# A change to a kernel

A Trainium2 kernel in raw Bass. Each change is traced through the code before it is run; then its result is given, and at the end why.

## The inputs

From the reference program:

~~~python
D_MODEL = 1024
BATCH = 1
SEQ = 512
DEPTH = 2
DEC_BATCH = 8
DEC_SEQ = 4
PAST_LEN = 4096
PAGE_SIZE = 128
N_EVEN = (DEPTH + 1) // 2
N_ODD = DEPTH // 2
N_VMIX = max(N_ODD - 1, 0)
MIX_A = D_MODEL // 2
H_A = 4
DV_A = MIX_A // H_A
DK_A = DV_A // 2
KA_DIM = H_A * DK_A
GK_RANK = 16
GK_NORM = 16.0
MIX_B = D_MODEL - MIX_A
H_B = 4
DV_B = MIX_B // H_B
N_B = 128
KB_DIM = H_B * N_B
SPLIT_SIZES = (KA_DIM, KA_DIM, MIX_A, MIX_A, GK_RANK, KB_DIM, KB_DIM, MIX_B, MIX_B)
IN_EVEN = sum(SPLIT_SIZES)
CHUNK = 64
LB_FLOOR = 1e-20
N_C = 64
H_C = D_MODEL // N_C
D_DECAY_LORA = 64
D_AAA_LORA = 64
D_MV_LORA = 32
D_GATE_LORA = 128
FFN_DIM = -(-8 * D_MODEL // (3 * 256)) * 256
PLE_DIM = 256
RMS_EPS = 1e-6
GN_EPS = 64e-5
kernel_name = 'gla_hgrn2_rwkv7_hybrid_step'
~~~

The reference program's inputs, by name, type and shape:

~~~text
x_prompt: float32 [1, 512, 1024]
x_sample: float32 [8, 4, 1024]
p_prompt: float32 [2, 1, 512, 256]
p_sample: float32 [2, 8, 4, 256]
state_gla: float32 [1, 8, 4, 64, 128]
state_hgrn: float32 [1, 8, 4, 128, 128]
state_rwkv: float32 [1, 8, 16, 64, 64]
state_shift: float32 [1, 8, 1024]
norm_mix: float32 [2, 1024]
norm_ffn: float32 [2, 1024]
norm_ple: float32 [2, 1024]
norm_final: float32 [1024]
w_in_even: float32 [1, 1024, 3600]
w_gk2: float32 [1, 16, 256]
b_gk: float32 [1, 256]
gla_norm: float32 [1, 128]
hgrn_gamma: float32 [1, 512]
hgrn_norm: float32 [1, 128]
w_out_even: float32 [1, 1024, 1024]
rw_mu: float32 [1, 6, 1024]
rw_wr: float32 [1, 1024, 1024]
rw_wk: float32 [1, 1024, 1024]
rw_wv: float32 [1, 1024, 1024]
rw_wo: float32 [1, 1024, 1024]
rw_w0: float32 [1, 1024]
rw_w1: float32 [1, 1024, 64]
rw_w2: float32 [1, 64, 1024]
rw_a0: float32 [1, 1024]
rw_a1: float32 [1, 1024, 64]
rw_a2: float32 [1, 64, 1024]
rw_v0: float32 [0, 1024]
rw_v1: float32 [0, 1024, 32]
rw_v2: float32 [0, 32, 1024]
rw_g1: float32 [1, 1024, 128]
rw_g2: float32 [1, 128, 1024]
rw_kk: float32 [1, 1024]
rw_ka: float32 [1, 1024]
rw_rk: float32 [1, 16, 64]
rw_lnw: float32 [1, 1024]
rw_lnb: float32 [1, 1024]
w_ffn_gate: float32 [2, 1024, 2816]
w_ffn_up: float32 [2, 1024, 2816]
w_ffn_down: float32 [2, 2816, 1024]
w_ple: float32 [2, 256, 1024]
w_ple_gate: float32 [2, 1024, 1024]
~~~

## The kernel

This version passes the check below. Parts that the changes do not touch are left out, as marked.

~~~python
from contextlib import ExitStack
import numpy as np
import concourse.bass as bass
from concourse import mybir
F32 = mybir.dt.float32
F32R = mybir.dt.float32r
ACT = mybir.ActivationFunctionType
ALU = mybir.AluOpType
ds = bass.ds
P = 128
D = 1024
KT = D // P
TP = 512
NB, ST = 8, 4
TS = NB * ST
T = TP + TS
# ... lines 17 to 21 left out
HA, DKA, HB, NBK, DV = 4, 64, 4, 128, 128
KTILES = HA * DKA // P + HB
CE = 64
NCE = TP // CE
# ... lines 26 to 32 left out
class Signal:
    def __init__(self, sem, name, seen, known):
        self.sem, self.name, self.seen, self.known, self.n = sem, name, seen, known, 0
    def done(self, step):
        self.n += 1
        assert (self.name, step) not in self.seen, (self.name, step)
        self.seen[self.name, step] = self.n
        return self.sem, 1
    def loaded(self, step):
        self.n += 16
        self.seen[self.name, step] = self.n
        return self.sem, 16
    def at(self, step):
        if self.known is not None:
            return self.sem, self.known[self.name, step]
        return self.sem, 1
# ... lines 49 to 51 left out
VCOL = {}
# ... lines 53 to 57 left out
def even_tables():
    p, t = np.arange(P)[:, None], np.arange(CE)[None, :]
    s = p % CE
    masks = [s == t]
# ... lines 62 to 68 stand in the diff
    return np.broadcast_to(keep, (P, T))
def odd_tables():
    p, t = np.arange(P)[:, None], np.arange(CO)[None, :]
    s = p % CO
    same_head = p // NC == np.arange(P)[None, :] // NC
# ... lines 74 to 78 left out
    sample = [(s < t) & (s // ST == t // ST), (s <= t) & (s // ST == t // ST)]
# ... lines 80 to 97 left out
TABC = 1104
def trunk(nc, a, o, known, seen, stop=99):
    ctx = ExitStack()
    with ctx:
# ... lines 102 to 105 left out
        class Section:
            def __init__(self, name):
                def signal(by):
                    return Signal(sem(f"{name}_{by}"), f"{name}_{by}", seen, known)
# ... lines 110 to 120 left out
        ones = sb("ones", [P, P])
        vec = sb("vectors", [P, 2, P])
        eps = sb("epsilons", [P, 3])
        eps_rms, eps_gn, bias17 = eps[:, 0:1], eps[:, 1:2], eps[:, 2:3]
        tab = sb("tables", [P, TABC])
# ... lines 126 to 128 left out
        ps = ctx.enter_context(nc.psum_tensor("ps", [P, 8, 512], F32))
        def col(name, i=0):
            half, at, _ = VCOL[name]
            return vec[:, half, at + i:at + i + 1]
# ... lines 133 to 136 left out
        bank_free = [sem("banksA_read"), sem("banksB_read")]
# ... lines 138 to 184 left out
        def each(eng, n, name, body, first=0):
# ... lines 186 to 230 left out
        def unit_products(pe, name, i, s, ready=None, freed=False, between=None):
# ... lines 232 to 235 left out
            pe.wait_ge(bank_free[s], use)
# ... lines 237 to 248 left out
        def pe_stage(pe, name, ready=None, freed=False):
# ... lines 250 to 253 left out
            first = 0
            if ready is not None:
                for s in range(len(units)):
                    unit_products(pe, name, 0, s, ready if s == 0 else None, freed and n == 1)
                first = 1
# ... lines 259 to 263 left out
        def cols(at, *shape):
            n = int(np.prod(shape))
            ap = mix[:, at:at + n]
            if len(shape) == 2:
                return ap.rearrange("p (a b) -> p a b", a=shape[0])
            if len(shape) == 3:
                return ap.rearrange("p (a b c) -> p a b c", a=shape[0], b=shape[1])
            return ap
        xtok = cols(0, 5, D)
        vrow = cols(5 * D, 2, P)
        gate = cols(8 * T, KT, T)
        vT = gate
        qq = cols(16 * T, KTILES, T)
        kk = cols(22 * T, KTILES, T)
        lg = cols(28 * T, KTILES, T)
        vtok = cols(34 * T, 5, D)
        ktok = cols(0, 5, KTILES * P)
        soft = cols(34 * T + 5 * D, KTILES, T)
        pT = cols(34 * T + 5 * D + 5 * KTILES * P, 8, 5, CE)
        qk = cols(0, LEVELS, T)
# ... lines 284 to 306 stand in the diff
            return h - HA + 2, 0, NBK
        heads_of = [[0, 1], [2, 3], [4], [5], [6], [7]]
        jobs = [(kt, h) for kt in range(KTILES) for h in heads_of[kt]]
        E0 = Section("embed")
        x_in = sem("input_loaded")
        def act_embed(act):
            act.dma_start(ident[:, :], a["ident"][:, 0:P]).then_inc(x_in, 16)
# ... lines 314 to 320 stand in the diff
                    shape = a[name].shape
                    flat = a[name]
                    if len(shape) == 1:
                        flat = flat.rearrange("(r c) -> r c", c=P)
# ... lines 325 to 333 left out
        def pe_embed(pe):
            pe.wait_ge(x_in, 16 * 3)
            for j, (tt, k4) in enumerate((t, k) for t in range(5) for k in range(2)):
                n = P if tt < 4 else TS
                if j >= 4:
                    pe.wait_ge(*E0.dve.at(f"x{j - 4}"))
# ... lines 340 to 342 left out
                mm.then_inc(*E0.pe.done(f"x{j}"))
            pe.wait_ge(*E0.dma.at("all"))
            pe.wait_ge(*E0.dve.at("x7"))
            for half, n in ((0, P), (1, 104)):
                mm = pe.transpose(ps[:, 6 + half, 0:n], vrow[0:n, half, :], ident[0:n, 0:n])
            mm.then_inc(*E0.pe.done("vec"))
        def dve_embed(dve):
# ... lines 350 to 352 left out
            for j, (tt, k4) in enumerate((t, k) for t in range(5) for k in range(2)):
                n = P if tt < 4 else TS
                dve.wait_ge(*E0.pe.at(f"x{j}"))
                dve.tensor_copy(hT[:, 4 * k4:4 * k4 + 4, tt * P:tt * P + n],
                                ps[:, 4 + j % 4, 0:4 * n].rearrange("p (k t) -> p k t", k=4)).then_inc(*E0.dve.done(f"x{j}"))
            dve.wait_ge(*E0.pe.at("vec"))
            dve.tensor_copy(vec[:, 0, :], ps[:, 6, 0:P])
            dve.tensor_copy(vec[:, 1, 0:104], ps[:, 7, 0:104]).then_inc(*E0.dve.done("vec"))
            dve.wait_ge(*E0.dve.at("vec"))
# ... lines 362 to 405 left out
        def dve_norm(dve, n):
            s = n.s
            for k in range(KT if n.number is None else 0):
# ... lines 409 to 411 left out
                else:
                    dve.wait_ge(*s.dve.at(f"sum{k - 1}"))
                    dve.tensor_tensor(n.sum, n.sum, n.sq[:, k % 2, :], ALU.add).then_inc(*s.dve.done(f"sum{k}"))
            dve.wait_ge(*s.act.at("rstd"))
# ... lines 416 to 429 left out
        def pool_norm(pool, n):
            if n.out is None:
                pool.wait_ge(*n.s.act.at("rstd"))
# ... lines 433 to 450 left out
        norm0 = Norm("mix0", lambda k: col("norm_mix", k), "f_b")
# ... lines 452 to 454 left out
        E4 = Section("even_chunks")
        E5 = Section("even_gate")
        K40 = float(2.0 ** 40)
        even_units = [(name, i, s, i == stages[name][0] - 1) for name in
                      ("f_b", "gk", "k_a", "q_a", "q_b", "v_a", "i_b", "g_a", "g_b")
                      for i in range(stages[name][0]) for s in range(len(stages[name][1]))]
# ... lines 461 to 466 stand in the diff
                unit_products(pe, name, i, s, tile_ready(norm0) if u == 0 else None, between=between)
                if u == 5:
                    pe.wait_ge(bank_free[0], used["k_a"][0])
                    pe.wait_ge(*E1.dma.at("wgk2"))
# ... lines 471 to 480 left out
        def value_rows(pe, u):
# ... lines 482 to 485 left out
            pe.transpose(ps[0:TS, 2 * s + 1, 0:P], vT[:, t, TP:T], ident[:, :]).then_inc(*E1.pe.done(f"vt{t}"))
        def act_even_in(act):
            act.dma_start(wgk2[0:16, :], a["w_gk2"][0]).then_inc(*E1.dma.loaded("wgk2"))
            decay, exps = act_decay(act), act_scores(act)
            for u, (name, i, s, last) in enumerate(even_units):
                act.wait_ge(mm_ok[s], used[name][s] + i + 1)
                if name == "gk":
                    act.activation(two(lrT)[0:16], out2(s)[0:16], ACT.Copy).then_inc(bank_free[s], 1)
                elif name == "q_b":
                    act.activation(two(qq[:, 2 + 2 * i + s, :]), out2(s), ACT.Copy).then_inc(bank_free[s], 1)
                elif u in value_tile:
                    t = value_tile[u]
                    act.activation(two(vT[:, t, :]), out2(s), ACT.Copy).then_inc(*E1.act.done(f"v{t}"))
                elif name in ("g_a", "g_b"):
                    t = 2 * i + s + (4 if name == "g_b" else 0)
                    act.activation(two(gate[:, t, :]), out2(s), ACT.Copy).then_inc(bank_free[s], 1)
                ahead(act_head, act, name, s, i, last)
                if u in (1, 3, 6, 7, 10, 12, 13, 14):
                    next(decay)
                if u in value_tile:
# ... lines 506 to 513 stand in the diff
                    for kt in range(3 * (u - 27), 3 * (u - 27) + 3):
                        act_ends(act, kt)
        def dve_even_in(dve):
            decay, factor = dve_decay(dve), dve_factors(dve)
            for u, (name, i, s, last) in enumerate(even_units):
                if name in ("f_b", "k_a", "q_a"):
                    dve.wait_ge(mm_ok[s], used[name][s] + i + 1)
                if name == "f_b":
                    dve.tensor_copy(two(lg[:, 2 + 2 * i + s, :]), out2(s)).then_inc(bank_free[s], 1)
                if name == "k_a":
                    dve.tensor_copy(two(kk[:, s, :]), out2(s)).then_inc(bank_free[s], 1)
                if name == "q_a":
                    dve.tensor_scalar(two(qq[:, s, :]), out2(s), DKA ** -0.5, None, ALU.mult).then_inc(bank_free[s], 1)
                ahead(dve_rest, dve, name, s, i, last)
                if u == 5:
                    dve.wait_ge(*E1.pe.at("gk2"))
                    for k in range(2):
                        dve.tensor_scalar(two(lg[:, k, :]), ps[:, 4 + 2 * k:6 + 2 * k, 0:TH], col("b_gk", k), None,
                                          ALU.add).then_inc(*E1.dve.done(f"z{k}"))
# ... lines 533 to 663 left out
        def dve_factors(dve):
            for s in range(2):
                dve.wait_ge(bank_free[s], used["q_b"][s])
            for n, (kt, level) in enumerate(steps):
# ... lines 668 to 672 left out
                if kt > 0:
                    dve.wait_ge(*E3.pe.at(f"g{heads_of[kt - 1][-1]}"))
# ... lines 675 to 678 left out
        def masked(dve, j):
            h = jobs[j][1]
            b0 = 4
# ... lines 682 to 684 left out
            for q in range(4):
# ... lines 686 to 688 left out
                if q > 1:
                    dve.wait_ge(*E3.dve.at(f"a{h}_{q - 1}"))
                dve.tensor_tensor(out.rearrange("p (l c t) -> p l c t", l=nl, c=4),
                                  ps[:, b0 + q, 0:nl * 256].rearrange("p (l c t) -> p l c t", l=nl, c=4), m,
                                  ALU.mult).then_inc(*E3.dve.done(f"m{h}_{q}"))
                if q > 0:
                    dve.wait_ge(*E3.dve.at(f"m{h}_{q}"))
                    dve.tensor_tensor(mt[:, 0, 0:nl * 256], mt[:, 0, 0:nl * 256], out, ALU.add).then_inc(
                        *E3.dve.done(f"a{h}_{q}"))
            dve.wait_ge(*E3.dve.at(f"a{h}_3"))
            dve.tensor_tensor(pT[:, h, 0:4, :], mt[:, 0, 0:256].rearrange("p (c t) -> p c t", c=4),
                              mt[:, 0, 256:512].rearrange("p (c t) -> p c t", c=4), ALU.add).then_inc(
                *E3.dve.done(f"p{h}"))
            dve.tensor_tensor(mt[0:TS, 1, 0:96].rearrange("p (l t) -> p l t", l=3),
                              ps[0:TS, b0 + 3, 256:352].rearrange("p (l t) -> p l t", l=3),
                              lvmask[0:TS, 0:3, 0:TS], ALU.mult).then_inc(*E3.dve.done(f"s{h}"))
            dve.wait_ge(*E3.dve.at(f"s{h}"))
# ... lines 706 to 712 stand in the diff
            dve.wait_ge(*E3.act.at(f"eq{kt}"))
            dve.tensor_tensor(kk[:, kt, :], kk[:, kt, :], e, ALU.mult).then_inc(*E3.dve.done(f"kh{kt}"))
            dve.tensor_tensor(qq[:, kt, :], qq[:, kt, :], b, ALU.mult)
            dve.tensor_copy(ebl[:, kt, 0:NCE], b[:, 0:TP].rearrange("p (n c) -> p n c", c=CE)[:, :, CE - 1])
            dve.tensor_copy(ebl[:, kt, NCE:NCE + NB], b[:, TP:T].rearrange("p (n c) -> p n c", c=ST)[:, :, ST - 1]
                            ).then_inc(*E3.dve.done(f"qh{kt}"))
        def act_scores(act):
            for n in range(len(steps)):
                act.wait_ge(*E3.pool.at(f"e{n}"))
                w = span(steps[n][1])
                act.activation(ee[:, n % 2, 0:w], ee[:, n % 2, 0:w], ACT.Exp).then_inc(*E3.act.done(f"e{n}"))
                yield
        def act_ends(act, kt):
            act.wait_ge(*E3.pool.at(f"eh{kt}"))
            act.activation(ee[:, kt % 2, :], ee[:, kt % 2, :], ACT.Exp)
            act.activation(lg[:, kt, :], lg[:, kt, :], ACT.Exp).then_inc(*E3.act.done(f"eq{kt}"))
        def pe_scores(pe, j):
            kt, h = jobs[j]
            _, r0, dk = rows(h)
            b0 = 4
            if j == 0:
                pe.wait_ge(*E1.dve.at("z1"))
                for s in range(2):
                    pe.wait_ge(bank_free[s], used["q_b"][s])
# ... lines 737 to 739 left out
            for level in range(LEVELS + 1):
                left = kk[r0:r0 + dk, kt, :] if level == 0 else qk[r0:r0 + dk, level - 1, :]
                right = qq[r0:r0 + dk, kt, :] if level == 0 else left
                if j > 0 and level % 2 == 0:
                    pe.wait_ge(*E3.dve.at(f"m{jobs[j - 1][1]}_{level // 2}"))
# ... lines 745 to 757 left out
        gla_out, hgrn_out, out_sem = sem("gla_sample_out"), sem("hgrn_sample_out"), sem("outputs_out")
        prompt_out = sem("even_prompt_states_out")
        loads4 = [Signal(sem(f"even_states{i}"), f"even_states{i}", seen, known) for i in range(KTILES)]
        def key_rows_even(pe, j):
            b0 = 4 + 2 * (j % 2)
            pe.wait_ge(*E3.dve.at(f"kh{j}"))
            if j < 2:
                pe.wait_ge(*E3.dve.at(f"ps{HA + HB - 1}"))
            else:
                pe.wait_ge(*E4.act.at(f"kt{j - 2}"))
# ... lines 768 to 778 stand in the diff
            for s in range(2):
                pe.wait_ge(bank_free[s], used["w_out"][s])
            pe.wait_ge(*E4.act.at(f"kt{KTILES - 1}"))
            pe.wait_ge(*E3.dve.at(f"qh{KTILES - 1}"))
            for tt in range(NCE // 2):
                pair = ((2 * tt, 0), (2 * tt + 1, 64))
                def keys_values(c, r, h):
                    kt, r0, dk = rows(h)
                    return pe.matmul(ps[r0:r0 + dk, kv_bank(c, kt), (kt % 4) * DV:(kt % 4 + 1) * DV],
                                     ktok[r:r + CE, tt, kt * P + r0:kt * P + r0 + dk],
                                     vtok[r:r + CE, tt, h * DV:(h + 1) * DV], start=True, stop=True)
                if tt > 0:
                    for c, _ in pair:
                        pe.wait_ge(*E4.dve.at(f"s{c - 2}_{KTILES - 1}"))
# ... lines 793 to 795 left out
                for h in range(4, 8):
                    for c, r in pair:
                        mm = keys_values(c, r, h)
                        if h == 7:
# ... lines 800 to 806 stand in the diff
                                       pT[r:r + CE, h, tt, :], start=h == 0, stop=c == 0, skip_group_check=True)
                        if c == 0 and h == 7:
                            mm.then_inc(*E4.pe.done("o0"))
                def carried(c, h):
                    kt, r0, dk = rows(h)
                    pe.wait_ge(*E4.dve.at(f"s{c - 1}_{kt}"))
                    return pe.matmul(ps[:, o_bank(c), h * CE:(h + 1) * CE], state[c % 3][r0:r0 + dk, kt, :],
                                     qq[r0:r0 + dk, kt, c * CE:(c + 1) * CE], start=False, stop=True,
                                     skip_group_check=True)
# ... lines 816 to 819 left out
                mm.then_inc(*E4.pe.done(f"rows{tt}"))
                pe.wait_ge(*E4.pe.at(f"rows{tt}"))
                for c, h in ((d, 0), (e, 1), (d, 2), (e, 3)):
                    if c > 0:
# ... lines 824 to 871 stand in the diff
            for c in range(NCE):
# ... lines 873 to 878 stand in the diff
                    dst = o["gla_prompt"][0, 0][2 * kt:2 * kt + 2].rearrange("h k v -> (h k) v")
# ... lines 880 to 900 stand in the diff
                    src = ps[:, kv_bank(c, kt), (kt % 4) * DV:(kt % 4 + 1) * DV]
                    dve.wait_ge(*E4.pe.at(f"s{c}"))
                    if c == 0:
                        dve.tensor_copy(state[1][:, kt, :], src).then_inc(*E4.dve.done(f"s{c}_{kt}"))
                        continue
                    dve.wait_ge(*E4.dve.at(f"s{c - 1}_{kt}"))
                    if c > 2:
                        dve.wait_ge(*E4.pe.at(f"o{c - 2}"))
# ... lines 909 to 935 stand in the diff
            def sample_state(name, kt):
                if kt < 2:
                    return [(64 * i, 64, a[name[0]][0][:, 2 * kt + i].rearrange("b k v -> k b v")) for i in range(2)]
                return [(0, P, a[name[1]][0][:, kt - 2].rearrange("b k v -> k b v"))]
            def load(kt):
                parts = sample_state(("state_gla", "state_hgrn"), kt)
                for n, (r0, nr, src) in enumerate(parts):
                    d = pool.dma_start(sst[kt][r0:r0 + nr, :, :], src)
                    d.then_inc(*loads4[kt].loaded(f"ss{kt}"))
            load(0)
            load(1)
            pool.wait_ge(*E3.dve.at(f"ps{HA + HB - 1}"))
# ... lines 948 to 1006 stand in the diff
                pe_stage(pe, name, ready)
            def act_part(act):
                def body(i, last):
                    for s in range(2):
                        act.wait_ge(mm_ok[s], used[name][s] + i + 1)
                        ahead(act_head, act, name, s, i, last)
                        if norm is not None:
                            act.wait_ge(bank_free[s], used[name][s] + i + 1)
                            square(act, norm, s, 2 * i + s)
                each(act, n, name, body)
            def dve_part(dve):
                if norm is not None:
                    clear_sum(dve, norm)
                def body(i, last):
                    for s in range(2):
                        dve.wait_ge(mm_ok[s], used[name][s] + i + 1)
                        h = hT[:, ds(2 * i + s, 1), :].rearrange("p one (h t) -> p (one h) t", h=2)
                        dve.tensor_tensor(h, h, out2(s), ALU.add).then_inc(bank_free[s], 1)
# ... lines 1025 to 1029 left out
        def gate_ready(pe, k):
            pe.wait_ge(*E5.dve.at(f"l{k}"))
# ... lines 1032 to 1260 left out
        def act_mix2(act):
# ... lines 1262 to 1267 left out
            for i in range(KT):
                act.wait_ge(*O0.pe.at(f"w2{i}"))
                b0 = 2 * (i % 2)
# ... lines 1271 to 1317 left out
        def pe_mix(pe):
# ... lines 1319 to 1333 left out
            for i in range(KT):
                b0 = 2 * (i % 2)
# ... lines 1336 to 1773 left out
        def pe_chunk(pe, q, j, preparation):
# ... lines 1775 to 1789 left out
            if n > 0:
# ... lines 1791 to 1801 left out
                for i, p, g in places:
# ... lines 1803 to 1806 left out
                    mm = pe.matmul(ps[64 * g:64 * g + 64, 5 + p, 256 + i * CO:256 + (i + 1) * CO], w, x, start=i == 0, stop=False,
                                   skip_group_check=True)
# ... lines 1809 to 1820 left out
            for i, p, g in places:
                r = slice(64 * p, 64 * p + 64)
                mm = pe.matmul(ps[64 * g:64 * g + 64, 5 + p, 256 + i * CO:256 + (i + 1) * CO], vu[r, j, i, g, :],
                               sc[r, g, 4 * j + i, CO:2 * CO], start=n == 0 and i == 0, stop=True,
                               skip_group_check=True)
# ... lines 1826 to 1832 left out
        def act_chunks_odd(act, q, preparation):
            vu = vus[q % 2]
            for j in chunks_of(q):
# ... lines 1836 to 1841 left out
                act.activation(vu[32:64, j, :, :, :].rearrange("p i g v -> p g i v"),
                               ps[32:64, 3:5, 0:256].rearrange("p g (i v) -> p g i v", i=4), ACT.Copy,
                               scale=-1.0).then_inc(*O2.act.done(f"U{n}"))
# ... lines 1845 to 1883 left out
        def pe_new_states(pe):
# ... lines 1885 to 1895 left out
            for b in range(NB + 1):
                b0 = 2 + 2 * (b % 2)
# ... lines 1898 to 1963 left out
        def act_ogate(act):
# ... lines 1965 to 1977 left out
            for i in range(-1, KT):
                if i + 1 < KT:
# ... lines 1980 to 1984 left out
                    rs = rso[:, (i + 1) % 2, :]
# ... lines 1986 to 2035 left out
        def dve_ogate(dve):
# ... lines 2037 to 2050 left out
            for i in range(KT):
# ... lines 2052 to 2064 left out
                dve.wait_ge(*O3.act.at(f"rs{i}"))
# ... lines 2066 to 2068 left out
                dve.scalar_tensor_tensor(out=y, in0=x, scalar=col("rw_lnb", i), in1=y, op0=ALU.add,
                                         op1=ALU.add).then_inc(*O3.dve.done(f"on{i}"))
# ... lines 2071 to 2082 left out
        def states_out(eng):
            eng.wait_ge(slot_out[0], 16 * (NB // 2 + 1))
            eng.wait_ge(slot_out[1], 16 * (NB // 2))
# ... lines 2086 to 2098 left out
        odd_late += [
            dict(tensor=pe_new_states, scalar=lambda e: [state_rows(e, O2.act, b) for b in range(NB + 1)],
                 vector=dve_new_states, gpsimd=pool_out),
            dict(tensor=pe_ogate, scalar=act_ogate, vector=dve_ogate),
            dict(tensor=out_odd[0], scalar=lambda e: (out_odd[1](e), states_out(e)), vector=out_odd[2]),
# ... lines 2104 to 2106 left out
        todo = [
            dict(sync=lambda e: [sp_stage(e, n) for n in order[:order.index("rw_r")]]),
            dict(vector=first_counts),
            dict(tensor=pe_embed, scalar=act_embed, vector=dve_embed),
            dict(scalar=lambda e: [act_head(e, "f_b", s, 0) for s in range(2)],
                 vector=lambda e: [dve_rest(e, "f_b", s, 0) for s in range(2)]),
# ... lines 2113 to 2119 stand in the diff
            dict(sync=lambda e: [sp_stage(e, n) for n in order[order.index("rw_r"):order.index("rw_o") + 1]]),
        ] + odd_parts + odd_late + [
            dict(sync=lambda e: [sp_stage(e, n) for n in order[order.index("rw_o") + 1:]]),
        ] + tail_parts[1] + [
            norm_part(norm_y), dict(tensor=pe_final, scalar=act_final, gpsimd=pool_final),
        ]
        todo = todo[:stop]
        with nc.Block() as block:
            @block.sync
            def _(sp):
# ... lines 2130 to 2133 left out
            def _(pe):
# ... lines 2135 to 2138 left out
            def _(act):
# ... lines 2140 to 2143 left out
            def _(dve):
# ... lines 2145 to 2148 left out
            def _(pool):
# ... lines 2150 to 2167 left out
    for _ in range(2):
# ... lines 2169 to 2182 left out
~~~

## The check

Each version is built for the chip and then run in the instruction-level simulator with its race detector on. The run must end, and the outputs must be finite and agree with the reference within bounds. A version can fail by a data race, a semaphore race, a deadlock, NaN or inf, wrong values, a read of memory that it has not written, or a refusal by the build. The simulator fills memory that was never written with NaN and refuses most reads of bytes that still belong to an earlier tile. The race detector takes semaphore waits and drains, with what follows from them, as order. Queue order serves between TensorE's matmuls and transposes, except in the row-tile case below; on another engine it does not order a compute instruction's write after an earlier compute instruction's read, whatever the distance. It also counts as data races, when nothing orders them, two engines on one PSUM bank and 32-partition quadrant, reads included; two matmuls from different row tiles of one tiling mode into one bank and quadrant; and two Pool instructions in which different Q7 cores both read or both write the same 16 partitions, the cores being counted from each operand's start partition. A wait on an engine's compute instruction covers its earlier compute instructions. Most reads of SBUF or PSUM bytes last written under another tensor's name are refused, padding included.

## Change 1, to the kernel above

~~~diff
--- before.py
+++ after.py
@@ -62,7 +62,8 @@
     for level in range(1, LEVELS + 1):
         m = 1 << (level - 1)
         masks.append((s // (2 * m) == t // (2 * m)) & (s % (2 * m) < m) & (t % (2 * m) >= m))
-    return np.concatenate(masks + [scan_resets(CE), p // ST == np.arange(NB)[None, :]], 1).astype(np.float32)
+    return np.concatenate(masks + [scan_resets(CE), p % TS // ST == np.arange(NB)[None, :],
+                                   p % TS == np.arange(TS)[None, :]], 1).astype(np.float32)
 def scan_resets(chunk):
     t = np.arange(T)
     keep = np.where(t < TP, t % chunk != 0, t % ST != 0)
@@ -284,23 +285,27 @@
         ee = soft[:, 0:2, :]
         mt = cols(LEVELS * T, 2, 512)
         oT = cols(22 * T, KT, T)
-        sq = cols(34 * T, 2, TP)
-        rstd = cols(34 * T + 2 * TP, 2, TP)
-        sq_s = cols(34 * T + 4 * TP, 8, TS)
-        rstd_s = cols(34 * T + 4 * TP + 8 * TS, 8, TS)
+        factor = cols(34 * T, 8, TP)
+        vtok4 = cols(34 * T + 4 * D, 2, DV)
+        ktok4 = cols(4 * KTILES * P, 2, P)
         lrT = cols(34 * T + 5 * D, T)
         wgk2 = cols(34 * T + 5 * D + 3300, HA * DKA)
         lbs = cols(34 * T + 5 * D + 5 * KTILES * P + 2500, 40)
         alias = nc.alloc_sbuf_tensor_at("even_scratch", [P, 8704], F32, offset=xs_byte)
-        state = [alias[:, at:at + 768].rearrange("p (k v) -> p k v", k=KTILES) for at in (0, 7168, 4864)]
+        state = [alias[:, at:at + 768].rearrange("p (k v) -> p k v", k=KTILES) for at in (0, 7936, 4864)]
         sst = [alias[:, 768:1792], alias[:, 1792:2816]] + [cols(34 * T + 5 * D + i * NB * DV, NB * DV) for i in range(3)]
         sst.append(cols(30 * T, NB * DV))
         sst = [ap.rearrange("p (b v) -> p b v", b=NB) for ap in sst]
         vx = alias[:, 2816:4864].rearrange("p (a b v) -> p a b v", a=2, b=NB)
+        qm = alias[:, 5632:5632 + KTILES * 256 + 32]
+        sq_s = alias[:, 7200:7456].rearrange("p (h t) -> p h t", h=8)
+        rstd_s = alias[:, 7456:7712].rearrange("p (h t) -> p h t", h=8)
+        iv = alias[:, 0:512], alias[:, 7936:8448]
         ebl = cols(34 * T + 5 * D + 3584, 96).rearrange("p (k c) -> p k c", k=KTILES)
         lvmask = tab[:, 0:7 * CE].rearrange("p (l t) -> p l t", l=7)
         resetE = tab[:, 7 * CE:7 * CE + T]
         batE = tab[:, 7 * CE + T:7 * CE + T + NB]
+        same_step = tab[:, 7 * CE + T + NB:7 * CE + T + NB + TS]
         def rows(h):
             if h < HA:
                 return h // 2, 64 * (h % 2), DKA
@@ -314,7 +319,7 @@
             act.dma_start(xtok[:, 0:4, :], a["x_prompt"][0].rearrange("(a p) d -> p a d", p=P)).then_inc(x_in, 16)
             act.dma_start(xtok[0:TS, 4, :], a["x_sample"].rearrange("b t d -> (b t) d")).then_inc(x_in, 16)
             act.dma_start(ones[:, :], a["ident"][:, P:2 * P]).then_inc(*E0.dma.loaded("o"))
-            act.dma_start(tab[:, 0:7 * CE + T + NB], a["even_tables"]).then_inc(*E0.dma.loaded("t"))
+            act.dma_start(tab[:, 0:7 * CE + T + NB + TS], a["even_tables"]).then_inc(*E0.dma.loaded("t"))
             for half, table in enumerate((VEC0, VEC1)):
                 at = 0
                 for name, n in table:
@@ -461,6 +466,8 @@
         value_tile = {u: u - 13 for u in range(13, 21)}
         job_after = {13: 0, 14: 1, 17: 2, 18: 3, 20: 4, 22: 5, 24: 6, 26: 7}
         steps_after = {10: 2, 11: 2, 12: 2, 15: 3, 16: 3, 18: 1, 19: 5, 20: 1, 21: 5, 22: 1, 23: 5, 24: 1, 25: 5}
+        def row_group(h):
+            return 32 * (0, 2, 1, 3, 0, 1, 2, 3)[h]
         def pe_even_in(pe):
             for u, (name, i, s, last) in enumerate(even_units):
                 between = (lambda: value_rows(pe, u - 1)) if u - 1 in value_tile else None
@@ -506,8 +513,8 @@
                     act.wait_ge(*E1.pe.at(f"vt{t}"))
                     act.activation(vtok[:, 0:4, t * P:(t + 1) * P], ps[:, 2 * s, :].rearrange("p (a c) -> p a c", a=4),
                                    ACT.Copy)
-                    act.activation(vtok[0:TS, 4, t * P:(t + 1) * P], ps[0:TS, 2 * s + 1, 0:P], ACT.Copy).then_inc(
-                        bank_free[s], 1)
+                    act.activation(vtok4[row_group(t):row_group(t) + TS, t // 4, :], ps[0:TS, 2 * s + 1, 0:P],
+                                   ACT.Copy).then_inc(bank_free[s], 1)
                 for _ in range(steps_after.get(u, 0)):
                     next(exps)
                 if u >= 27:
@@ -706,7 +713,7 @@
             dve.tensor_tensor(mt[0:TS, 1, 0:32], mt[0:TS, 1, 0:32], mt[0:TS, 1, 32:64], ALU.add).then_inc(
                 *E3.dve.done(f"s2{h}"))
             dve.wait_ge(*E3.dve.at(f"s2{h}"))
-            dve.tensor_tensor(pT[0:TS, h, 4, 0:TS], mt[0:TS, 1, 0:32], mt[0:TS, 1, 64:96], ALU.add).then_inc(
+            dve.tensor_tensor(pT[row_group(h):row_group(h) + TS, h, 4, 0:TS], mt[0:TS, 1, 0:32], mt[0:TS, 1, 64:96], ALU.add).then_inc(
                 *E3.dve.done(f"ps{h}"))
         def dve_ends(dve, kt):
             b, e = lg[:, kt, :], ee[:, kt % 2, :]
@@ -768,11 +775,12 @@
             for c in range(4):
                 pe.transpose(ps[:, b0, c * P:(c + 1) * P], kk[:, j, c * P:(c + 1) * P], ident[:, :])
             pe.transpose(ps[0:TS, b0 + 1, 0:P], kk[:, j, TP:T], ident[:, :]).then_inc(*E4.pe.done(f"kt{j}"))
-        normed_after = {0: (0, 1), 1: (2, 3), 2: (4, 5), 3: (6, 7)}
+        kv_banks = {(0, 0): 1, (1, 0): 2, (0, 1): 5, (1, 1): 6, (2, 0): 4, (3, 0): 0, (4, 0): 1, (5, 0): 2,
+                    (2, 1): 5, (3, 1): 6, (4, 1): 4, (5, 1): 7}
         def kv_bank(c, kt):
             return 4 * (c % 2) + 1 + kt // 4
         def o_bank(c):
-            return 4 * (c % 2) + 3 * (c // 2 % 2)
+            return 4 * (c % 2) + (3 if c >= 2 else 0)
         def pe_chunks(pe):
             for j in range(3, KTILES):
                 key_rows_even(pe, j)
@@ -800,7 +808,7 @@
                             mm.then_inc(*E4.pe.done(f"s{c}"))
                 if tt >= 2:
                     for c, _ in pair:
-                        pe.wait_ge(*E4.act.at(f"o{c - 4}"))
+                        pe.wait_ge(*E4.act.at(f"o{c - 2}"))
                 for h in range(8):
                     for c, r in pair:
                         mm = pe.matmul(ps[:, o_bank(c), h * CE:(h + 1) * CE], vtok[r:r + CE, tt, h * DV:(h + 1) * DV],
@@ -824,48 +832,82 @@
                         mm = carried(c, h)
                         if h >= 2:
                             mm.then_inc(*E4.pe.done(f"o{c}"))
-            pe.wait_ge(*E4.act.at(f"o{NCE - 1}"))
+                if tt == 1:
+                    pe_carried_samples(pe)
+                if tt == 2:
+                    pe_sample_outputs(pe)
             pe.wait_ge(*E4.dve.at(f"s{NCE - 1}_{KTILES - 1}"))
+            for g in range(2):
+                pe_sample_states(pe, (0, 1), g)
+            pe.wait_ge(*E4.act.at("os"))
+            pe.matmul(ps[:, 0, 8 * TS:16 * TS], ones[:, :], sq_s.rearrange("p h t -> p (h t)"), start=True,
+                      stop=True).then_inc(*E5.pe.done("ms"))
+            for c in (NCE - 2, NCE - 1):
+                pe.wait_ge(*E4.act.at(f"o{c}"))
+            pe_norm_sums(pe, 0)
+            pe.wait_ge(*E5.act.at("ms"))
+            for kt in range(2):
+                pe.wait_ge(*E4.dve.at(f"ss{kt}"))
+            pe_sample_states(pe, (2, 3, 4, 5), 0)
+            pe_norm_sums(pe, 4)
+            for kt in range(2, KTILES):
+                pe.wait_ge(*E4.dve.at(f"sa{kt}"))
+            for h in (6, 7):
+                pe.wait_ge(*E5.act.at(f"m{h}"))
+            pe_sample_states(pe, (2, 3, 4, 5), 1)
+        def pe_carried_samples(pe):
+            pe.wait_ge(*E4.pool.at("qm"))
+            for c in range(2):
+                pe.wait_ge(*E4.act.at(f"o{c}"))
             for kt in range(KTILES):
-                b0 = 4 * (kt % 2)
                 pe.wait_ge(*loads4[kt].at(f"ss{kt}"))
-                if kt >= 2:
-                    pe.wait_ge(*E4.dve.at(f"ss{kt - 2}"))
+                for b in range(NB):
+                    for h in heads_of[kt]:
+                        _, r0, dk = rows(h)
+                        g = 32 * (b % 4)
+                        pe.matmul(ps[g:g + TS, 4 * (h % 2), h // 2 * DV:(h // 2 + 1) * DV],
+                                  qm[r0:r0 + dk, kt * 256 + b * TS:kt * 256 + (b + 1) * TS], sst[kt][r0:r0 + dk, b, :],
+                                  start=b < 4, stop=b >= 4, skip_group_check=True)
+                for h in heads_of[kt]:
+                    g = row_group(h)
+                    out = TS * (h // 2)
+                    mm = pe.matmul(ps[out:out + TS, 4 * (h % 2), h // 2 * DV:(h // 2 + 1) * DV], pT[g:g + TS, h, 4, 0:TS],
+                                   vtok4[g:g + TS, h // 4, :], start=False, stop=True, skip_group_check=True)
+                mm.then_inc(*E4.pe.done(f"si{kt}"))
+        def pe_sample_outputs(pe):
+            for h in range(8):
+                pe.wait_ge(*E4.act.at(f"iv{h % 2}" if h else "iv1"))
+                mm = pe.matmul(ps[:, 0, h * TS:(h + 1) * TS], iv[h % 2][:, h // 2 * DV:(h // 2 + 1) * DV], same_step,
+                               start=True, stop=True)
+            mm.then_inc(*E4.pe.done("so"))
+        def pe_sample_states(pe, kts, g):
+            for kt in kts:
                 for h in heads_of[kt]:
                     _, r0, dk = rows(h)
-                    pe.wait_ge(*E4.pool.at(f"vx{h}"))
-                    for g in range(2):
-                        mm = pe.matmul(ps[r0:r0 + dk, b0 + g, :], ktok[0:TS, 4, kt * P + r0:kt * P + r0 + dk],
-                                       vx[0:TS, h % 2, 4 * g:4 * g + 4, :].rearrange("p b v -> p (b v)"), start=True,
-                                       stop=True)
-                    mm.then_inc(*E4.pe.done(f"vx{h}"))
-                for h in heads_of[kt]:
-                    _, r0, dk = rows(h)
-                    if h > 0:
-                        pe.wait_ge(*E4.pe.at(f"so{h - 1}"))
-                    pe.matmul(ps[:, 3, h * TS:(h + 1) * TS], vtok[0:TS, 4, h * DV:(h + 1) * DV], pT[0:TS, h, 4, 0:TS],
-                              start=True, stop=False, skip_group_check=True)
-                    for b in range(NB):
-                        mm = pe.matmul(ps[:, 3, h * TS + b * ST:h * TS + (b + 1) * ST], sst[kt][r0:r0 + dk, b, :],
-                                       qq[r0:r0 + dk, kt, TP + b * ST:TP + (b + 1) * ST], start=False, stop=True,
-                                       skip_group_check=True)
-                    mm.then_inc(*E4.pe.done(f"so{h}"))
-                for h in normed_after.get(kt, ()):
-                    pe_norm_sum(pe, h)
-        def pe_norm_sum(pe, h):
-            pe.wait_ge(*E5.act.at(f"sq{h}"))
-            if h >= 2:
-                pe.wait_ge(*E5.act.at(f"m{h - 2}"))
-            pe.matmul(ps[:, 6 + h % 2, 0:TP], ones[:, :], sq[:, h % 2, :], start=True, stop=True).then_inc(
-                *E5.pe.done(f"m{h}"))
+                    r = row_group(h)
+                    pe.wait_ge(*E4.pool.at(f"vx{h // 4}"))
+                    mm = pe.matmul(ps[r0:r0 + dk, kv_banks[kt, g], :], ktok4[r:r + TS, h // 4, r0:r0 + dk],
+                                   vx[r:r + TS, h // 4, 4 * g:4 * g + 4, :].rearrange("p b v -> p (b v)"), start=True,
+                                   stop=True)
+                mm.then_inc(*E4.pe.done(f"kv{kt}_{g}"))
+        def pe_norm_sums(pe, first):
+            pe.wait_ge(*E5.act.at(f"sq{first}"))
+            for h in range(first, first + 4):
+                if h >= 2:
+                    pe.wait_ge(*E5.act.at(f"m{h - 2}"))
+                pe.matmul(ps[:, 3 + 4 * (h % 2), 0:TP], ones[:, :], factor[:, h, :], start=True, stop=True).then_inc(
+                    *E5.pe.done(f"m{h}"))
         def act_chunks(act):
             for j in range(KTILES):
                 b0 = 4 + 2 * (j % 2)
                 act.wait_ge(*E4.pe.at(f"kt{j}"))
                 act.activation(ktok[:, 0:4, j * P:(j + 1) * P], ps[:, b0, :].rearrange("p (c k) -> p c k", c=4),
                                ACT.Copy)
-                act.activation(ktok[0:TS, 4, j * P:(j + 1) * P], ps[0:TS, b0 + 1, 0:P], ACT.Copy).then_inc(
-                    *E4.act.done(f"kt{j}"))
+                for h in heads_of[j]:
+                    _, r0, dk = rows(h)
+                    mm = act.activation(ktok4[row_group(h):row_group(h) + TS, h // 4, r0:r0 + dk],
+                                        ps[0:TS, b0 + 1, r0:r0 + dk], ACT.Copy)
+                mm.then_inc(*E4.act.done(f"kt{j}"))
             for s in range(2):
                 act.wait_ge(bank_free[s], used["w_out"][s])
             act.activation(gate, gate, ACT.Silu).then_inc(*E4.act.done("gate"))
@@ -873,6 +915,19 @@
                 act.wait_ge(*E4.pe.at(f"o{c}"))
                 act.activation(oT[:, :, c * CE:(c + 1) * CE], ps[:, o_bank(c), :].rearrange("p (h t) -> p h t", h=8),
                                ACT.Copy).then_inc(*E4.act.done(f"o{c}"))
+                if c == 3:
+                    act.wait_ge(*E4.pe.at(f"si{KTILES - 1}"))
+                    for i in range(2):
+                        act.activation(iv[i], ps[:, 4 * i, :], ACT.Copy).then_inc(*E4.act.done(f"iv{i}"))
+                if c == 5:
+                    act.wait_ge(*E4.pe.at("so"))
+                    out = ps[:, 0, 0:8 * TS].rearrange("p (h t) -> p h t", h=8)
+                    act.activation(sq_s, out, ACT.Square)
+                    act.activation(oT[:, :, TP:T], out, ACT.Copy).then_inc(*E4.act.done("os"))
+            for first in (0, 4):
+                act.wait_ge(*E4.act.at(f"o{NCE - 1}"))
+                act.activation(factor[:, first:first + 4, :], oT[:, first:first + 4, 0:TP], ACT.Square).then_inc(
+                    *E5.act.done(f"sq{first}"))
             act.wait_ge(*E4.dve.at(f"s{NCE - 1}_{KTILES - 1}"))
             for kt in range(KTILES):
                 if kt < 2:
@@ -880,21 +935,20 @@
                 else:
                     dst = o["hgrn_prompt"][0, 0][kt - 2]
                 act.dma_start(dst, state[NCE % 3][:, kt, :]).then_inc(prompt_out, 16)
-            for h in range(2):
-                prompt_square(act, h)
-            for h in range(8):
-                act.wait_ge(*E5.pe.at(f"m{h}"))
-                if h >= 2:
-                    act.wait_ge(*E5.dve.at(f"n{h - 2}"))
-                act.activation(rstd[:, h % 2, :], ps[:, 6 + h % 2, 0:TP], ACT.Ln, bias=eps_rms,
-                               scale=1.0 / DV).then_inc(*E5.act.done(f"m{h}"))
-                act.wait_ge(*E5.act.at(f"m{h}"))
-                act.activation(rstd[:, h % 2, :], rstd[:, h % 2, :], ACT.Exp, scale=-0.5).then_inc(*E5.act.done(f"r{h}"))
-                if h < 6:
-                    prompt_square(act, h + 2)
-        def prompt_square(act, h):
-            act.wait_ge(*E4.act.at(f"o{NCE - 1}"))
-            act.activation(sq[:, h % 2, :], oT[:, h, 0:TP], ACT.Square).then_inc(*E5.act.done(f"sq{h}"))
+            act.wait_ge(*E5.pe.at("ms"))
+            act.activation(rstd_s, ps[:, 0, 8 * TS:16 * TS].rearrange("p (h t) -> p h t", h=8), ACT.Ln, bias=eps_rms,
+                           scale=1.0 / DV).then_inc(*E5.act.done("ms"))
+            for first in (0, 4):
+                for h in range(first, first + 4):
+                    act.wait_ge(*E5.pe.at(f"m{h}"))
+                    act.activation(factor[:, h, :], ps[:, 3 + 4 * (h % 2), 0:TP], ACT.Ln, bias=eps_rms,
+                                   scale=1.0 / DV).then_inc(*E5.act.done(f"m{h}"))
+                if first == 0:
+                    act.wait_ge(*E5.act.at("ms"))
+                    act.activation(rstd_s, rstd_s, ACT.Exp, scale=-0.5).then_inc(*E5.act.done("rs"))
+                act.wait_ge(*E5.act.at(f"m{first + 3}"))
+                act.activation(factor[:, first:first + 4, :], factor[:, first:first + 4, :], ACT.Exp, scale=-0.5).then_inc(
+                    *E5.act.done(f"r{first}"))
         def dve_chunks(dve):
             for c in range(NCE):
                 for kt in range(KTILES):
@@ -909,27 +963,42 @@
                     dve.scalar_tensor_tensor(out=state[(c + 1) % 3][:, kt, :], in0=state[c % 3][:, kt, :],
                                              scalar=ebl[:, kt, c:c + 1], in1=src, op0=ALU.mult,
                                              op1=ALU.add).then_inc(*E4.dve.done(f"s{c}_{kt}"))
-            for kt in range(KTILES):
-                b0 = 4 * (kt % 2)
-                dve.wait_ge(*E4.pe.at(f"so{heads_of[kt][-1]}"))
-                dve.wait_ge(*loads4[kt].at(f"ss{kt}"))
-                new = sst[kt]
-                dve.tensor_tensor(new, new, ebl[:, kt, NCE:NCE + NB].unsqueeze(2).to_broadcast([P, NB, DV]),
-                                  ALU.mult).then_inc(*E4.dve.done(f"sm{kt}"))
-                dve.wait_ge(*E4.dve.at(f"sm{kt}"))
-                new = new.rearrange("p (g b) v -> p g (b v)", g=2)
-                dve.tensor_tensor(new, new, ps[:, b0:b0 + 2, :], ALU.add).then_inc(*E4.dve.done(f"ss{kt}"))
-                for h in normed_after.get(kt, ()):
-                    dve_normed(dve, h)
+                if c == 5:
+                    for kt in range(KTILES):
+                        dve.wait_ge(*E4.pe.at(f"si{kt}"))
+                        dve.wait_ge(*loads4[kt].at(f"ss{kt}"))
+                        dve.tensor_tensor(sst[kt], sst[kt], ebl[:, kt, NCE:NCE + NB].unsqueeze(2).to_broadcast([P, NB, DV]),
+                                          ALU.mult).then_inc(*E4.dve.done(f"sm{kt}"))
+            for kt, g in ((0, 0), (1, 0), (0, 1), (1, 1), (2, 0), (3, 0), (4, 0), (5, 0)):
+                new_sample_state(dve, kt, g)
+            for h in range(8):
+                if h == 4:
+                    dve_normed_samples(dve)
+                dve_normed(dve, h)
+        def new_sample_state(dve, kt, g):
+            dve.wait_ge(*E4.dve.at(f"sm{kt}"))
+            dve.wait_ge(*E4.pe.at(f"kv{kt}_{g}"))
+            new = sst[kt][:, 4 * g:4 * g + 4, :].rearrange("p b v -> p (b v)")
+            dve.tensor_tensor(new, new, ps[:, kv_banks[kt, g], :], ALU.add).then_inc(
+                *E4.dve.done(f"ss{kt}" if g else f"sa{kt}"))
         def dve_normed(dve, h):
             gain = col("gla_norm") if h < HA else col("hgrn_norm")
             y = oT[:, h, 0:TP]
-            dve.wait_ge(*E5.act.at(f"r{h}"))
-            dve.scalar_tensor_tensor(out=y, in0=y, scalar=gain, in1=rstd[:, h % 2, :], op0=ALU.mult,
+            dve.wait_ge(*E5.act.at(f"r{h // 4 * 4}"))
+            dve.scalar_tensor_tensor(out=y, in0=y, scalar=gain, in1=factor[:, h, :], op0=ALU.mult,
                                      op1=ALU.mult).then_inc(*E5.dve.done(f"n{h}"))
             dve.wait_ge(*E4.act.at("gate"))
             dve.wait_ge(*E5.dve.at(f"n{h}"))
             dve.tensor_tensor(y, y, gate[:, h, 0:TP], ALU.mult).then_inc(*E5.dve.done(f"y{h}"))
+        def dve_normed_samples(dve):
+            dve.wait_ge(*E4.act.at("os"))
+            dve.wait_ge(*E5.act.at("rs"))
+            for lo, hi, gain in ((0, HA, col("gla_norm")), (HA, 8, col("hgrn_norm"))):
+                y = oT[:, lo:hi, TP:T]
+                dve.scalar_tensor_tensor(out=y, in0=y, scalar=gain, in1=rstd_s[:, lo:hi, :], op0=ALU.mult,
+                                         op1=ALU.mult).then_inc(*E5.dve.done(f"ns{lo}"))
+            dve.wait_ge(*E5.dve.at(f"ns{HA}"))
+            dve.tensor_tensor(oT[:, :, TP:T], oT[:, :, TP:T], gate[:, :, TP:T], ALU.mult).then_inc(*E5.dve.done("ys"))
         def pool_chunks(pool):
             pool.wait_ge(mm_ok[0], used["w_out"][0])
             pool.wait_ge(mm_ok[1], used["w_out"][1])
@@ -948,59 +1017,41 @@
             pool.wait_ge(*E3.dve.at(f"qh{KTILES - 1}"))
             for kt in range(2, KTILES):
                 load(kt)
-            vxs = [h for kt in range(KTILES) for h in heads_of[kt]]
-            for h in vxs[0:2]:
-                masked_values(pool, h)
-            for h in vxs[2:]:
-                masked_values(pool, h)
+            pool.memset(qm, 0.0).then_inc(*E4.pool.done("qz"))
+            pool.wait_ge(*E4.pool.at("qz"))
+            for kt in range(KTILES):
+                own = qm[:, kt * 256:kt * 256 + 288].rearrange("p (b x) -> p b x", x=TS + ST)[:, :, 0:ST]
+                mm = pool.tensor_copy(own, qq[:, kt, TP:T].rearrange("p (b i) -> p b i", b=NB))
+            mm.then_inc(*E4.pool.done("qm"))
+            for i in range(2):
+                pool.tensor_tensor(vx[:, i, :, :], vtok4[:, i, :].unsqueeze(1).to_broadcast([P, NB, DV]),
+                                   batE.unsqueeze(2).to_broadcast([P, NB, DV]), ALU.mult).then_inc(
+                    *E4.pool.done(f"vx{i}"))
             for kt in range(KTILES):
                 pool.wait_ge(*E4.dve.at(f"ss{kt}"))
                 for r0, nr, dst in sample_state_out(kt):
                     pool.dma_start(dst, sst[kt][r0:r0 + nr, :, :]).then_inc(gla_out if kt < 2 else hgrn_out, 16)
-        def masked_values(pool, h):
-            if h >= 2:
-                pool.wait_ge(*E4.pe.at(f"vx{h - 2}"))
-            pool.tensor_tensor(vx[0:TS, h % 2, :, :],
-                               vtok[0:TS, 4, h * DV:(h + 1) * DV].unsqueeze(1).to_broadcast([TS, NB, DV]),
-                               batE[0:TS, :].unsqueeze(2).to_broadcast([TS, NB, DV]), ALU.mult).then_inc(
-                *E4.pool.done(f"vx{h}"))
         def sample_state_out(kt):
             if kt < 2:
                 return [(64 * i, 64, o["gla_sample"][0][:, 2 * kt + i].rearrange("b k v -> k b v")) for i in range(2)]
             return [(0, P, o["hgrn_sample"][0][:, kt - 2].rearrange("b k v -> k b v"))]
         def act_gate(act):
-            act.wait_ge(*E4.pe.at("so7"))
-            out = ps[:, 3, 0:8 * TS].rearrange("p (h t) -> p h t", h=8)
-            act.activation(sq_s, out, ACT.Square).then_inc(*E5.act.done("sqs"))
-            act.activation(oT[:, :, TP:T], out, ACT.Copy).then_inc(*E4.act.done("os"))
-            act.wait_ge(*E5.pe.at("ms"))
-            act.activation(rstd_s, ps[:, 2, 0:8 * TS].rearrange("p (h t) -> p h t", h=8), ACT.Ln, bias=eps_rms,
-                           scale=1.0 / DV).then_inc(*E5.act.done("ms"))
-            act.wait_ge(*E5.act.at("ms"))
-            act.activation(rstd_s, rstd_s, ACT.Exp, scale=-0.5).then_inc(*E5.act.done("rs"))
+            act.wait_ge(gla_out, 16 * 4)
+            act.wait_ge(prompt_out, 16 * KTILES)
+            act.wait_ge(*E4.pe.at(f"kv{KTILES - 1}_1"))
             act.wait_ge(*E5.dve.at("ys"))
             for h in range(8):
+                act.wait_ge(*E5.dve.at(f"y{h}"))
                 act.activation(xh[:, h, :], oT[:, h, :], ACT.Copy).then_inc(*E5.act.done(f"h{h}"))
-        def pe_gate(pe):
-            pe.wait_ge(*E5.act.at("sqs"))
-            pe.matmul(ps[:, 2, 0:8 * TS], ones[:, :], sq_s.rearrange("p h t -> p (h t)"), start=True, stop=True).then_inc(
-                *E5.pe.done("ms"))
         def dve_gate(dve):
             dve.wait_ge(gla_out, 16 * 4)
             dve.wait_ge(prompt_out, 16 * KTILES)
-            dve.wait_ge(*E4.act.at("os"))
-            dve.wait_ge(*E5.act.at("rs"))
-            for lo, hi, gain in ((0, HA, col("gla_norm")), (HA, 8, col("hgrn_norm"))):
-                y = oT[:, lo:hi, TP:T]
-                dve.scalar_tensor_tensor(out=y, in0=y, scalar=gain, in1=rstd_s[:, lo:hi, :], op0=ALU.mult,
-                                         op1=ALU.mult).then_inc(*E5.dve.done(f"ns{lo}"))
-            dve.wait_ge(*E5.dve.at(f"ns{HA}"))
-            dve.tensor_tensor(oT[:, :, TP:T], oT[:, :, TP:T], gate[:, :, TP:T], ALU.mult).then_inc(*E5.dve.done("ys"))
-            dve.wait_ge(*E5.dve.at("ys"))
             for h in range(8):
                 dve.wait_ge(*E5.act.at(f"h{h}"))
                 dve.tensor_tensor(xl[:, h, :], oT[:, h, :], xh[:, h, :].bitcast(F32), ALU.subtract).then_inc(
                     *E5.dve.done(f"l{h}"))
+            for kt in range(2, KTILES):
+                new_sample_state(dve, kt, 1)
         def add_stage(name, ready, norm=None):
             n, units = stages[name]
             def pe_part(pe):
@@ -2113,7 +2164,7 @@
             norm_part(norm0),
             dict(tensor=pe_even_in, scalar=act_even_in, vector=dve_even_in, gpsimd=pool_scores),
             dict(tensor=pe_chunks, scalar=act_chunks, vector=dve_chunks, gpsimd=pool_chunks),
-            dict(tensor=pe_gate, scalar=act_gate, vector=dve_gate),
+            dict(scalar=act_gate, vector=dve_gate),
             dict(tensor=out_even[0], scalar=out_even[1], vector=out_even[2]),
             dict(scalar=act_hgrn_out),
         ] + tail_parts[0] + [
~~~

### Trace

1. The hunks, in order.
- `even_tables`: the batch mask repeats every 32 partitions and a `[P, 32]` table `same_step` is added.
- Buffers: `factor`, `vtok4`, `ktok4` and `qm` are new; `sq_s`, `rstd_s` and `state[1]` move (to 7936); `iv` is `alias[:, 0:512], alias[:, 7936:8448]`.
- `act_embed`: the table load grows by TS.
- `row_group(h)`: 0, 64, 32, 96, 0, 32, 64, 96.
- `act_even_in`: sample values go to `vtok4`. `masked`: sample scores go to `pT[row_group(h)...]`.
- `kv_banks` is added, `o_bank` changed, and the wait becomes `o{c - 2}`.
- `pe_chunks`: sample work after tt = 1 and tt = 2, with new tail functions.
- `act_chunks`: `ktok4` copies, `iv` at c = 3, sample outputs at c = 5, batched norms.
- `dve_chunks`: state decay at c = 5, half updates by `new_sample_state`, `dve_normed_samples`.
- `pool_chunks`: builds `qm` and two `vx` tiles. `act_gate` and `dve_gate` are rearranged, and `pe_gate` is removed.

2. Tables. 7·64 + 544 + 8 + 32 = 1032, below TABC = 1104. The concatenation gives masks 448, resets 544, batch 8, step 32, in the order of the slices. This closes.

3. Alias layout, columns of 8704: state[0] 0–767, sst 768–2815, vx 2816–4863, state[2] 4864–5631, qm 5632–7199 (6·256 + 32 = 1568), sq_s 7200–7455, rstd_s 7456–7711, state[1] 7936–8703. Only `iv` shares columns: iv[0] lies in state[0] (kt 0 to 3) and iv[1] in state[1] (kt 0 to 3). Step 8 follows that up.

4. Does `qm` hold the right blocks? `own` for kt starts at kt·256 with step 36 and width 4, so block b has its columns at b·32 + b·4. The last, kt = 5 and b = 7, ends at 1280 + 256. The slice to kt·256 + 288 reaches 1568, exactly the end. Zeroes are completed under `qz` before the copies. This closes.

5. `pe_carried_samples`, accumulation bits. Head h uses bank 4·(h % 2), columns (h // 2)·128. For b = 0..3, `start=b < 4` opens quadrants 0, 32, 64, 96; b = 4..7 add. The value matmul then adds in quadrant `TS * (h // 2)`. Head 2's start clears the bits of bank 0, head 0's included, but head 0 is already finished, and the Trainium skill's PSUM page says only bits are cleared, not data. This closes.

6. Row tiles there. Heads 0 and 2 read rows 0–63 into bank 0, heads 1 and 3 rows 64–127 into bank 4, and heads 4 to 7 read all rows. The 32-row matmuls into bank 0 come from row groups 0, 32, 0, 64 into quadrants 0, 1, 2, 3; those into bank 4 from 64, 96, 32, 96, again one per quadrant. No two row tiles of one mode meet in a bank and quadrant.

7. Is there a cycle of waits near the sample work? PE after tt = 1 waits for `qm`, `o0`, `o1` and the loads; Pool makes `qm` after `qh5` and the loads. ACT at c = 3 waits for `o3` and `si5`, both issued by the end of tt = 1. PE at tt = 2 waits for `o2` and `o3` from ACT, which precede the `iv` copies, and later for `iv`. ACT at c = 5 waits for `so`, issued after `o5`. DVE's decay block at c = 5 waits for `si{kt}` and the loads. No cycle appears here. `o_bank` gives 0, 4, 3, 7, 3, 7, 3, 7, so samples keep banks 0 and 4 once `o0` and `o1` are copied.

8. Are state[0] and state[1] idle while `iv` lives? The ACT write is, after c = 3, `act.activation(iv[i], ps[:, 4 * i, :], ACT.Copy)`, gated by `o3` and `si5`. The read is in `pe_sample_outputs`, called `if tt == 2`, after that pair's `carried` matmuls. The state writer is `out=state[(c + 1) % 3][:, kt, :], in0=state[c % 3][:, kt, :]`.
- c = 0 writes state[1], c = 1 writes state[2], c = 2 writes state[0].
- c = 3 reads state[0] and writes state[1].
- c = 4 reads state[1] and writes state[2].
- c = 5 reads state[2] and writes state[0].
- PE `carried(4, h)` reads `state[c % 3]` = state[1], waiting for `s3_{kt}`.

9. What orders ACT's iv[1] write against DVE's c = 3 write of the same columns 7936–8447? DVE waits for `E4.pe.at("s3")`, `s2_{kt}` and `o1`; none depends on ACT's `iv`. ACT waits for `o3`, and `carried(3)` needs only `s2_{kt}`. `pe_carried_samples` takes no `E4.dve` wait for s3. PE's own wait for `s3_5` comes at tt = 2, after `si5` has been signalled. So the printed waits leave a write after a write between two engines with no order. Likewise iv[0] overwrites state[0] while DVE's c = 3 may still be reading it as `in0`.

10. Could the left-out lines 793–795 or 816–819 supply the order? An added PE wait for s3 could settle the c = 3 pair, but not the next one. State[1] must last until `carried(4)`, which signals `o4`, while ACT writes iv[1] before its wait for `o4`. DVE's c = 4 also reads state[1]. PE waits for `iv` only in `pe_sample_outputs`, after the tt = 2 carried matmuls. Making ACT wait on them would need a wait in the ACT lines, which are printed in full at that point. The conflict does not rest on an unseen line.

11. iv[0] at the far end: DVE's c = 5 writes state[0] after `s5`, `s4` and `o3`, and has no wait for `so`, whereas PE reads iv[0] until `so`. The decay block that waits for `si{kt}` follows that write and would not protect it. This is a second unordered pair on the same scheme.

12. The remaining places, briefly. `factor` covers 34T to 34T + 4095, the old `vtok` rows, and is written after `o7`, when the prompt products have ended; `vtok4` begins at 34T + 4096, beyond it. In the tail, bank 0 columns 256–511 carry `ms` while columns 0–255 were copied under `os`, which PE awaits. `sa{kt}` and `ss{kt}` name distinct halves of `sst`. `act_gate` waits for `y{h}` before copying each head. None of these is met before chunk 3.

13. Weighing. The overlay of `iv` on live recurrence states is met at chunks 3 to 5, on every schedule, since no printed wait separates the accesses. The damaged values would also be wrong in the outputs, but with the detector on the unordered SBUF accesses are reported first. The forecast is a data race between ACT's `iv` copies and the DVE and PE accesses to `state[0]` and `state[1]`.

Verdict before the run: it fails with a data race (chance of passing: 4 in 100).

### Result

The version failed with a data race.

~~~text
RaceCondition: Single-core race (core 0)
WRITE(even_scratch_53) without proper synchronization with prior op READ(even_scratch_53) which is DVE instruction #314, but this WRITE is only synchronized with DVE instructions through #313.
Prior Instruction I-16464 : DVE TensorScalarPtr wait:S[even_chunks_pe]>=11 out=[dt.float32@even_scratch_53_set+7936:[[8704, 128], [1, 128]]] in=[dt.float32@even_scratch_53_set:[[8704, 128], [1, 128]], dt.float32@mix_set+27203:[[30016, 128], [1, 1]], dt.float32@ps_set+2560:[[4096, 128], [1, 128]]] op0=AluOpType.mult reverse0=False op1=AluOpType.add reverse1=False apply_transpose=False is_tensor_scalar_addr=False is_scalar_tensor_tensor=True is_tensor_tensor_scan=False negate_second_output=False  update:S[even_chunks_dve]++1
Current Instruction I-14270 : ACT Activation wait:S[even_chunks_pe]>=22 out=[dt.float32@even_scratch_53_set:[[8704, 128], [1, 512]]] in=[dt.float32@ps_set:[[4096, 128], [1, 512]], 0, 1, 0] func=ActivationFunctionType.Copy  update:S[even_chunks_act]++1
~~~

## Trying a fix

Step 9 found it, in its iv[0] pair: DVE #314 writes state[1] at 7936 from state[0], with ebl column 27203, so c = 3; ACT's I-14270 writes iv[0] over columns 0–511. Separate columns for both iv tiles also cure steps 10 and 11.

~~~diff
--- before.py
+++ after.py
@@ -301,5 +301,5 @@
         sq_s = alias[:, 7200:7456].rearrange("p (h t) -> p h t", h=8)
         rstd_s = alias[:, 7456:7712].rearrange("p (h t) -> p h t", h=8)
-        iv = alias[:, 0:512], alias[:, 7936:8448]
+        iv = cols(30 * T + NB * DV, 512), cols(30 * T + NB * DV + 512, 512)
         ebl = cols(34 * T + 5 * D + 3584, 96).rearrange("p (k c) -> p k c", k=KTILES)
         lvmask = tab[:, 0:7 * CE].rearrange("p (l t) -> p l t", l=7)
~~~

The tiles take mix columns 17344–18367, between the end of sst[5] and vtok at 18496. Only lg lay there, last read under qh5; Pool's qm follows qh5, and ACT reaches iv through si5, which follows qm. PE's reads end at so, and no later printed even tile uses the range. No count changes. What remains is a second fault in the tail's shared banks or sample arithmetic that the race hid; the printed waits there appear to close. Chance of passing: 80 in 100.

The patched version passed the check.

The pass confirms that the patched version runs clean under the race detector with outputs in bounds; it was not run on a chip. The patch cures the fault: both `iv` tiles leave the state slots, and the pairs of steps 10 and 11 go with them. No wait was added. It gives up only the sharing of columns with the state slots, and takes instead 1024 columns of `mix` that `lg` has left. That nothing else uses these columns meanwhile, and that `lg` is last read under `qh5`, rests in part on left-out lines, such as those of `pool_scores`; the run reported no conflict there. No single hunk of the change was tested alone.

## Why change 1 failed

The rule comes from the check's text: only semaphore waits and drains, with what follows from them, order a write after an earlier read on another engine. Before the change no other printed tile of `even_scratch` shared columns with a state slot, and PE's sample matmuls in `pe_chunks` began after its wait for the last chunk's state updates.

A run on a chip could go wrong: the Trainium skill's architecture page makes the engines independent and calls unsynchronised access a real hazard, so a state could be overwritten before its use. Not run.

The trace in hindsight. Steps 8 to 11 decided it, and they hold. Step 8 set out the lifetimes, and step 9 named the reported pair: "iv[0] overwrites state[0] while DVE's c = 3 may still be reading it as `in0`".

Step 10 met the left-out lines and did not lean on them: `iv[1]` conflicts with `carried(4, h)` whatever they hold. The failing run stopped before showing that pair or step 11's. The patched version's pass in the simulator also settles there the questions of steps 5 to 7 and 12 on accumulation, row tiles, waits and tail buffers.

To carry over. When a change lays a temporary over bytes that another tensor uses, such as a slot of a rotating state buffer, list that tensor's reads and writes. Find the wait or drain, or what follows from them, that orders each one against the temporary's writes, and each of its writes against the temporary's reads. Between two TensorE matmuls or transposes queue order serves, except for matmuls from different row tiles of one tiling mode into one bank and quadrant.
